# A change to a kernel

A Trainium2 kernel in raw Bass. Each change is traced through the code before it is run; then its result is given, and at the end why.

## The inputs

From the reference program:

~~~python
D_MODEL = 1024
BATCH = 1
SEQ = 128
DEPTH = 2
DEC_BATCH = 1
DEC_SEQ = 1024
PAST_LEN = 128
GRID_W = 64
HEAD_DIM = 64
ROPE_PAIRS = HEAD_DIM // 4
ROPE_THETA = 10000.0
Q_BLOCK = 128
EPS = 1e-6
DA_HEADS = 4
DA_VDIM = 2 * HEAD_DIM
DA_QK_W = DA_HEADS * 2 * HEAD_DIM
DA_W = DA_HEADS * DA_VDIM
ML_HEADS = 4
ML_DIM = 128
ML_W = ML_HEADS * ML_DIM
ML_CHUNK = 128
N_GATES = 2 * 2 * ML_HEADS
EVEN_WIDTHS = (DA_QK_W, DA_QK_W, DA_W, ML_W, ML_W, ML_W, ML_W, N_GATES)
EVEN_IN = 2 * DA_QK_W + DA_W + 4 * ML_W + N_GATES
MIX_W = DA_W + ML_W
GQA_Q_HEADS = 16
GQA_KV_HEADS = 4
GQA_GROUP = GQA_Q_HEADS // GQA_KV_HEADS
ODD_WIDTHS = (GQA_Q_HEADS * HEAD_DIM, GQA_KV_HEADS * HEAD_DIM, GQA_KV_HEADS * HEAD_DIM)
ODD_IN = (GQA_Q_HEADS + 2 * GQA_KV_HEADS) * HEAD_DIM
D_FF = -(-8 * D_MODEL // (3 * 256)) * 256
N_EVEN = (DEPTH + 1) // 2
N_ODD = DEPTH // 2
F32 = jnp.float32
kernel_name = 'hybrid_flow_diffattn_mlstm_gqa_step'
~~~

The reference program's inputs, by name, type and shape:

~~~text
x_prompt: float32 [1, 128, 1024]
x_sample: float32 [1, 1024, 1024]
c: float32 [1, 1024]
cache_da_k: float32 [1, 1, 128, 4, 2, 64]
cache_da_v: float32 [1, 1, 128, 4, 128]
state_mlstm_C: float32 [1, 1, 2, 4, 128, 128]
state_mlstm_n: float32 [1, 1, 2, 4, 128]
state_mlstm_m: float32 [1, 1, 2, 4]
cache_gqa_k: float32 [1, 1, 128, 4, 64]
cache_gqa_v: float32 [1, 1, 128, 4, 64]
c_ctx: float32 [1024]
norm1: float32 [2, 1024]
norm2: float32 [2, 1024]
w_mod: float32 [2, 1024, 6144]
b_mod: float32 [2, 6144]
w_in_even: float32 [1, 1024, 3600]
b_gate_even: float32 [1, 2, 2, 4]
qk_gain_even: float32 [1, 2, 2, 64]
lam_even: float32 [1, 4, 64]
da_norm_even: float32 [1, 128]
ml_norm_even: float32 [1, 128]
w_out_even: float32 [1, 1024, 1024]
w_in_odd: float32 [1, 1024, 1536]
qk_gain_odd: float32 [1, 2, 64]
w_out_odd: float32 [1, 1024, 1024]
w_ffn_in: float32 [2, 1024, 5632]
w_ffn_out: float32 [2, 2816, 1024]
~~~

## The kernel

This version passes the check below. Parts that the changes do not touch are left out, as marked.

~~~python
from contextlib import ExitStack
import numpy as np
import concourse.bass as bass
from concourse import mybir
F32 = mybir.dt.float32
F32R = mybir.dt.float32r
ACT = mybir.ActivationFunctionType
ALU = mybir.AluOpType
AX = mybir.AxisListType
P = 128
D = 1024
KB = D // P
NT = 9
# ... lines 14 to 19 left out
UNITS = 6
# ... lines 21 to 26 stand in the diff
ML_D = 128
# ... lines 28 to 30 left out
_SIZES = [("ident", P), ("mask_fwd", P), ("mask_bwd", P), ("cos", NL * 32), ("sin", NL * 32),
# ... lines 32 to 40 left out
class Link:
    def __init__(self, eng, sem, base=0):
        self.eng, self.sem, self.base, self.n = eng, sem, base, 0
# ... lines 44 to 47 left out
class Program:
    def __init__(self, nc, t):
        self.nc, self.t = nc, t
        self.stack = ExitStack()
        self.sems, self.counting, self.cleared = [], [], []
        self.n_buf = 0
    def sem(self, name):
        if self.cleared:
            handle = self.cleared.pop()
        else:
            handle = self.stack.enter_context(self.nc.semaphore(name + f"_{len(self.sems)}"))
            self.sems.append(handle)
        self.counting.append(handle)
        return handle
    def clear_semaphores(self):
        handles = self.counting
        self.counting = []
        self.cleared += handles
        with self.nc.Block() as block:
            @block.sync
            def _(sync):
                for h in handles[0::4]:
                    sync.sem_clear(h)
            @block.scalar
            def _(act):
                for h in handles[1::4]:
                    act.sem_clear(h)
            @block.vector
            def _(dve):
                for h in handles[2::4]:
                    dve.sem_clear(h)
            @block.gpsimd
            def _(pool):
                for h in handles[3::4]:
                    pool.sem_clear(h)
    def sb(self, stack, name, shape, dt=F32):
        self.n_buf += 1
        return stack.enter_context(self.nc.sbuf_tensor(f"{name}_{self.n_buf}", shape, dt))
    def ps(self, stack, name, shape):
        self.n_buf += 1
        return stack.enter_context(self.nc.psum_tensor(f"{name}_{self.n_buf}", shape, F32))
# ... lines 89 to 91 left out
    def load_parameters(self):
        nc = self.nc
        loaded, own, silu = self.sem("par_loaded"), self.sem("par_vector"), self.sem("par_scalar")
        lam = self.par("lam").rearrange("p (a b) -> p a b", a=4)
        with ExitStack() as s:
# ... lines 97 to 99 left out
            with nc.Block() as block:
# ... lines 101 to 104 left out
                def _(act):
# ... lines 106 to 108 left out
                    nc.scalar.activation(exps[:], dots[:], ACT.Exp).then_inc(silu, 1)
                @block.vector
                def _(dve):
                    link = Link(dve, own)
                    dve.wait_ge(loaded, 16)
                    link(nc.vector.tensor_tensor(prod[:], lam[:, 0:4:2, :], lam[:, 1:4:2, :], ALU.mult))
                    link(nc.vector.tensor_reduce(dots[:], prod[:], AX.X, ALU.add))
                    dve.wait_ge(silu, 2)
                    link(nc.vector.memset(self.map_weight[:, 0:1], 1.0))
                    link(nc.vector.tensor_tensor(self.map_weight[:, 1:2], exps[:, 1:2], exps[:, 0:1], ALU.subtract))
                    link(nc.vector.tensor_scalar(self.map_weight[:, 1:2], self.map_weight[:, 1:2], -LAM_INIT, None, ALU.add))
                    link(nc.vector.tensor_scalar(self.par("da_norm"), self.par("da_norm"), 1.0 - LAM_INIT, None, ALU.mult))
                @block.gpsimd
                def _(pool):
# ... lines 123 to 135 stand in the diff
                n = i - self.first
                if n >= self.slots:
# ... lines 138 to 163 stand in the diff
        return nc.vector.scalar_tensor_tensor(out=self.norm_scale[layer][which][:], in0=self.mod[layer][:, 24 * which + 8:24 * which + 16, :],
                                              scalar=1.0, in1=gain[:, :, None].broadcast_to([P, KB, 2]), op0=ALU.add, op1=ALU.mult)
    class Ahead:
        def __init__(self, program, stack, name, pieces, width, sources):
            self.raw = program.sb(stack, name, [P, pieces, width])
            self.loaded = [program.sem(f"{name}_loaded{i}") for i in range(pieces)]
            self.sources = sources
# ... lines 171 to 177 stand in the diff
        first = layer == 0 and which == 0
        keep = layer == 1 and which == 0
        groups = [(0, 1), (1, 4), (5, 4)]
        items = [(t0, n, k) for t0, n in groups for k in range(KB)]
        loaded = [self.sem(f"x_loaded{t}") for t in range(NT)] if first else []
        stored = self.sem("x_stored")
        squared, rms, normed, turned = (self.sem(f"norm_{x}") for x in ("squared", "rms", "normed", "turned"))
        scaled, split, rpow, gate_turned, gate_read = (self.sem(f"norm_{x}") for x in ("scaled", "split", "pow", "gate_turned", "gate_read"))
        x = self.x
        NB, NH = 4, 3
        mod_own = self.sem("norm_mod_own")
        with ExitStack() as s:
            xn = self.sb(s, "x_normed", [P, NT, D])
            ss = self.sb(s, "x_squares", [P, NT])
            rstd = self.sb(s, "x_rstd", [P, NT])
            h = self.sb(s, "h_scaled", [P, NH, 512])
# ... lines 194 to 201 stand in the diff
                    if first:
                        for t in range(NT):
                            sync.dma_start(x[:, t], self.t["x"][:, t]).then_inc(loaded[t], 16)
                        pieces.load(sync, MOD_FIRST)
                    if ahead is not None:
                        ahead.start(sync)
                    if keep:
                        sync.dma_start(self.t["x_kept"], x[:]).then_inc(stored, 16)
                        sync.wait_ge(stored, 16)
                @block.scalar
                def _(act):
                    def squares(group):
                        t0, cnt = group
                        for t in range(t0, t0 + cnt):
                            if first:
                                act.wait_ge(loaded[t], 16)
                            nc.scalar.activation(xn[:, t], x[:, t], ACT.Square, accum_out=ss[:, t:t + 1]).then_inc(squared, 1)
                    def scale_and_shift(which_group):
                        for n in range(which_group * KB, (which_group + 1) * KB):
                            t0, cnt, k = items[n]
                            act.wait_ge(turned, n + 1)
                            if n >= NH:
                                act.wait_ge(split, 2 * (n - NH + 1))
                            c = 0 if t0 == 0 else 1
                            nc.scalar.activation(h[:, n % NH, 0:cnt * P], bank[:, n % NB, 0:cnt * P], ACT.Identity,
                                                 scale=scale[:, k, c:c + 1], bias=shift[:, k, c:c + 1]).then_inc(scaled, 1)
                    squares(groups[0])
# ... lines 229 to 234 stand in the diff
                        squares(groups[2])
# ... lines 236 to 243 left out
                def _(dve):
                    def normalise(i):
                        t0, cnt = groups[i]
                        dve.wait_ge(squared, t0 + cnt)
                        nc.vector.tensor_scalar(ss[:, t0:t0 + cnt], ss[:, t0:t0 + cnt], 1.0 / D, EPS, ALU.mult, ALU.add).then_inc(rms, 1)
# ... lines 249 to 251 left out
                    def split_parts(which_group):
                        for n in range(which_group * KB, (which_group + 1) * KB):
# ... lines 254 to 256 left out
                            nc.vector.tensor_copy(hi, h[:, n % NH, 0:cnt * P]).then_inc(split, 1)
                            dve.wait_ge(split, 2 * n + 1)
                            nc.vector.tensor_tensor(self.lo[k // 4][:, k % 4, t0 * P:(t0 + cnt) * P], h[:, n % NH, 0:cnt * P],
                                                    hi.bitcast(F32), ALU.subtract).then_inc(split, 1)
                    if gate_out is not None:
                        for n in range(4):
                            dve.wait_ge(gate_turned, n + 1)
                            nc.vector.tensor_copy(gate_out[:, n // 2, 512 * (n % 2):512 * (n % 2) + 512], gbank[:, n]).then_inc(gate_read, 1)
                    normalise(0)
# ... lines 266 to 273 stand in the diff
                    if not first:
# ... lines 275 to 278 left out
                def _(pe):
                    for n in range(4 if gate_out is not None else 0):
                        for j in range(4):
                            k = 4 * (n % 2) + j
# ... lines 283 to 289 stand in the diff
                        if n >= NB:
                            pe.wait_ge(scaled, n - NB + 1)
                        for j in range(cnt):
                            mm = nc.tensor.transpose(bank[:, n % NB, j * P:(j + 1) * P],
                                                     xn[:, t0 + j, k * P:(k + 1) * P], self.ident)
                        mm.then_inc(turned, 1)
    def gate_rows(self, layer, which, out, ahead):
        nc = self.nc
        gate = self.mod[layer][:, 24 * which + 16:24 * which + 24, :]
        turned, read, read_odd = self.sem("gate_turned"), self.sem("gate_read"), self.sem("gate_read_odd")
# ... lines 300 to 323 left out
    def project(self, weights, chunks, out=None, residual=None, normed=(), ahead=None):
        nc = self.nc
        RAW = 2 if residual is None else 1
# ... lines 327 to 329 left out
        OB = NT if out is not None else 2
        squared, summed, powed, scaled, gained, roped, own = (self.sem("qk_" + x) for x in
            ("squared", "summed", "pow", "scaled", "gained", "roped", "vector"))
        stored = [self.sem(f"tile_stored{i}") for i in range(OB)]
# ... lines 334 to 345 left out
        with ExitStack() as s:
            raw = self.sb(s, "w_raw", [P, RAW, 4 * 512]) if ahead is None else ahead.raw
# ... lines 348 to 350 left out
            if normed:
# ... lines 352 to 354 left out
                total = self.sb(s, "qk_sums", [P, 8])
# ... lines 356 to 358 left out
            with nc.Block() as block:
                @block.sync
                def _(sync):
# ... lines 362 to 365 left out
                    if residual is not None:
                        src = self.t["x"] if residual["first"] else self.t["x_kept"]
# ... lines 368 to 471 left out
                def _(dve):
# ... lines 473 to 511 left out
                    def body(c, parity, again):
# ... lines 513 to 524 left out
                        for t in range(NT):
# ... lines 526 to 528 left out
                            else:
                                cols = slice(c * 512, (c + 1) * 512)
                                slot = (c * NT + t) % OB
# ... lines 532 to 543 left out
        loaded, raw = ahead.loaded, ahead.raw
# ... lines 545 to 548 left out
        stored = self.sem("y_stored")
# ... lines 550 to 590 left out
                        def turn(j):
                            u, nxt = TURN[j]
                            if nxt:
                                act.wait_ge(up_sum if u % 2 else gate_sum, g * 2 + u // 2 + 1)
                            elif not first:
                                act.wait_ge(y_sum, g * 18)
                            make(g * (UNITS // RAW) + (4 + j) // RAW + 1, (4 + j) % RAW, u)
# ... lines 598 to 710 left out
        RING = 4
# ... lines 712 to 801 left out
            def __init__(self, t, h, ctx):
                self.t, self.h, self.ctx = t, h, ctx
                self.groups, self.blocks = (1, 1) if ctx else (3, 3)
                self.chunks, self.width = (1, P) if ctx else (3, CW)
                self.n = t * M + h
                self.s = self.n * 2 if ctx else (t - 1) * (6 * M) + (2 * M + 6 * h)
                self.bank = (2 * h if ctx else 6 * h) % 4
                self.tr = self.n if ctx else (t - 1) * (3 * M) + (M + 3 * h)
                self.ring = h if ctx else M + 3 * h
                self.slot = h % 2
# ... lines 812 to 865 left out
                    def load(t, h):
                        heads = src[0, t] if isinstance(t, int) else src[0, bass.ds(t, 1)].rearrange("a p x -> p (a x)")
                        heads = heads[:, P * h:P * h + P].rearrange("p (m d) -> p m d", d=HD)
                        for j in range(2):
                            sync.dma_start(qd[:, h, :, j], heads).then_inc(q_loaded[h], 16)
# ... lines 871 to 936 left out
                    def turn(v, i):
                        if v is None or i >= v.groups:
                            return
                        if i == 0:
                            pe.wait_ge(mixed, v.n + 1)
                        if not (v.ctx and v.h < 2):
                            pe.wait_ge(pt_lo, v.tr + (i - 1))
                        for b in range(v.blocks):
                            k = i * v.blocks + b
                            mm = nc.tensor.transpose(tbank[:, (v.ring + i) % 2, b * P:(b + 1) * P],
                                                     first_map[:, v.slot, k * P:(k + 1) * P], self.ident)
                        mm.then_inc(pt_turned, 1)
# ... lines 949 to 1114 left out
    def grouped_queries(self, src, keys, values):
# ... lines 1116 to 1126 left out
            def __init__(self, t, g, ctx):
                self.t, self.g, self.ctx = t, g, ctx
                self.blocks = 1 if ctx else NB
                self.chunks, self.width = (1, P) if ctx else (3, CW)
                self.n = t * M + g
                self.heads = self.n * M
                self.s = self.n * M if ctx else (t - 1) * (3 * M * M) + (M * M + 3 * M * g)
                self.tr = self.n if ctx else (t - 1) * (M * NB) + (M + NB * g)
                self.ring = g if ctx else M + NB * g
                self.sums = self.n * M if ctx else (t - 1) * (3 * M * M) + (M * M + 3 * M * g)
                self.slot = g % 2
# ... lines 1138 to 1162 left out
        with ExitStack() as s2:
# ... lines 1164 to 1180 left out
            with nc.Block() as block:
                @block.sync
                def _(sync):
                    def load(t, g):
                        heads = src[g // 2, t] if isinstance(t, int) else src[g // 2, bass.ds(t, 1)].rearrange("a p x -> p (a x)")
                        heads = heads[:, 256 * (g % 2):256 * (g % 2) + 256].rearrange("p (h d) -> p h d", d=HD)
                        for j in range(2):
                            sync.dma_start(qd[:, g, :, j], heads).then_inc(q_loaded[g], 16)
# ... lines 1189 to 1195 left out
                def _(pool):
# ... lines 1197 to 1211 left out
                    def split_output(w):
                        pool.wait_ge(o_read, w.n + 1)
                        cols = slice(w.t * P, (w.t + 1) * P) if isinstance(w.t, int) else bass.ds(w.t * P, P)
                        half, mine = w.g // 2, slice(2 * w.g % 4, 2 * w.g % 4 + 2)
# ... lines 1216 to 1226 left out
                def _(pe):
# ... lines 1228 to 1250 left out
                    def turn(v, i, nxt):
                        if v is None or i >= v.blocks:
                            return
                        if i == 0:
                            pe.wait_ge(scaled, v.heads + M)
                            if nxt is not None:
                                pe.wait_ge(q_lo, nxt.n + 1)
                        bank_free(v, i)
                        for m in range(M):
                            mm = nc.tensor.transpose(tbank[:, (v.ring + i) % 3, m * P:(m + 1) * P],
                                                     probs[:, v.slot, m, i * P:(i + 1) * P], self.ident)
                        mm.then_inc(pt_turned, 1)
# ... lines 1263 to 1317 left out
                def _(act):
# ... lines 1319 to 1321 left out
                    def exps(x, m, w):
                        act.wait_ge(m_done, x.heads + m + 1)
                        for c in range(x.chunks):
                            if m == 0 and w is not None:
                                act.wait_ge(pt_turned, w.tr + (1 if w.ctx else 3 * c + 3))
                            nc.scalar.activation(probs[:, x.slot, m, c * x.width:(c + 1) * x.width],
                                                 sbank[:, (m * x.chunks + c) % 4, 0:x.width], ACT.Exp,
                                                 bias=nb[:, m % 2:m % 2 + 1], scale=-1.0,
# ... lines 1330 to 1367 left out
                def _(dve):
# ... lines 1369 to 1396 left out
                    def take_output(w):
# ... lines 1398 to 1401 left out
                        nc.vector.tensor_tensor(oT[HD:P], obank[0:HD, 1:M:2], low_part[:, 1:M:2], ALU.add).then_inc(o_read, 1)
                    def step(x, v, w, nxt):
# ... lines 1404 to 1415 left out
                            take_output(w)
# ... lines 1417 to 1429 stand in the diff
            wg_lo = self.sb(s, "gate_weights_lo", [P, KB * P], F32R)
# ... lines 1431 to 1436 left out
            mp = self.sb(s, "m_before", [R, NT])
# ... lines 1438 to 1444 stand in the diff
                    link = Link(dve, own)
# ... lines 1446 to 1452 left out
                    bias = self.par("b_gate")
# ... lines 1454 to 1487 left out
                    for t in range(NT):
                        dve.wait_ge(cols_turned, t + 1)
                        src = cb[:, t % 2, 0:NQ * R].rearrange("p (q r) -> p q r", q=NQ)
                        nc.vector.tensor_copy(self.gate_cols[:, t, :, 0, :], src[:, :, 0:4])
                        nc.vector.tensor_copy(self.gate_cols[:, t, :, 1, :], src[:, :, 32:36]).then_inc(cols_read, 1)
                @block.scalar
                def _(act):
                    act.wait_ge(loaded, 16)
                    nc.scalar.activation(wg_hi[:], wg[:], ACT.Copy).then_inc(w_hi, 1)
                    act.wait_ge(own, self.n_abs)
# ... lines 1498 to 1505 stand in the diff
                    pool.memset(m[:], 0.0)
                    pool.memset(row[:], 0.0).then_inc(row_zero, 1)
# ... lines 1508 to 1514 stand in the diff
                    sync.wait_ge(stored, 32)
                @block.tensor
                def _(pe):
                    pe.wait_ge(w_lo, 1)
                    for k in range(KB):
                        wh, wl = wg_hi[:, k * P:(k + 1) * P], wg_lo[:, k * P:(k + 1) * P]
                        for w, tokens in ((wh, self.hi), (wh, self.lo), (wl, self.hi)):
                            for n in range(3):
# ... lines 1523 to 1529 stand in the diff
                            pe.wait_ge(cols_read, t - 1)
# ... lines 1531 to 1537 stand in the diff
        s = ExitStack()
        kk = self.sb(s, "ml_k", [P, NT, H * W])
        vv = self.sb(s, "ml_v", [P, NT, H, AUG])
        qT = self.sb(s, "ml_qT", [P, NT, H * P])
# ... lines 1542 to 1549 stand in the diff
        with ExitStack() as s2:
            q = self.sb(s2, "ml_q", [P, 2, H * W])
            kT = self.sb(s2, "ml_kT", [P, 2, H * P])
            qb = self.ps(s2, "ml_q_bank", [P, 2, 512])
            kb = self.ps(s2, "ml_k_bank", [P, 2, 512])
            sb_ = self.ps(s2, "ml_s_bank", [P, 2, 512])
            with nc.Block() as block:
                @block.sync
                def _(sync):
                    for t in range(NT):
                        if t >= 2:
                            sync.wait_ge(turned, t - 1)
                        sync.dma_start(q[:, t % 2], src[3, t]).then_inc(q_loaded[t % 2], 16)
                        sync.dma_start(kk[:, t], src[4, t]).then_inc(q_loaded[t % 2], 16)
# ... lines 1564 to 1570 stand in the diff
                    pool.memset(vv[:, :, :, W:AUG], 1.0)
# ... lines 1572 to 1576 left out
                def _(pe):
# ... lines 1578 to 1586 left out
                    for t in range(NT):
# ... lines 1588 to 1591 left out
                        for h in range(H):
                            cols = slice(h * P, (h + 1) * P)
                            nc.tensor.transpose(qb[:, t % 2, cols], q[:, t % 2, cols], self.ident)
                            mm = nc.tensor.transpose(kb[:, t % 2, cols], kk[:, t, cols], self.ident)
# ... lines 1596 to 1609 stand in the diff
                        dve.wait_ge(turned, t + 1)
# ... lines 1611 to 1623 left out
        with ExitStack() as s2:
# ... lines 1625 to 1638 left out
            halves = lambda x: x.rearrange("p (a b) e -> p a b e", a=2)
# ... lines 1640 to 1644 left out
            def over_turns(body):
                for i, turn in enumerate(turns):
                    body(turn, turns[i + 1] if i + 1 < 2 * NT else None, turns[i - 1] if i > 0 else None)
            with nc.Block() as block:
                @block.sync
                def _(sync):
                    sync.wait_ge(state_done, 2)
# ... lines 1652 to 1658 stand in the diff
                        if not first:
# ... lines 1660 to 1675 left out
                    def add(n, d, tile, first):
# ... lines 1677 to 1693 left out
                def _(pe):
# ... lines 1695 to 1701 left out
                    def body(turn, nxt, last):
# ... lines 1703 to 1705 left out
                        if not first:
# ... lines 1707 to 1711 left out
                                                      start=True, stop=True)
# ... lines 1713 to 1719 stand in the diff
                            mm = nc.tensor.matmul(ab[:, h // 2, h % 2, 0:AUG], pt[:, d, h * P:(h + 1) * P], v(h), start=True, stop=True)
# ... lines 1721 to 1723 left out
                            pe.wait_ge(state_done, n)
# ... lines 1725 to 1731 stand in the diff
                def _(act):
                    def weights(n, d, tile, first):
                        act.wait_ge(arg_done, n + 1)
                        for h in range(H):
                            cols = slice(h * P, (h + 1) * P)
                            nc.scalar.activation(wt[:, d, cols], arg[:, d, cols], ACT.Exp, bias=col[:, d, A, h:h + 1]).then_inc(w_done, 1)
# ... lines 1738 to 1743 stand in the diff
                def _(dve):
                    def weight_arg(n, d, tile, first):
                        mask = self.par("mask_fwd" if d == 0 else "mask_bwd")
                        dve.wait_ge(r_turned, n + 1)
                        nc.vector.scalar_tensor_tensor(out=arg[:, d].rearrange("p (h t) -> p h t", h=H), in0=rb[:].rearrange("p (h t) -> p h t", h=H),
                                                       scalar=-1.0, in1=mask[:, None, :].broadcast_to([P, H, P]),
                                                       op0=ALU.mult, op1=ALU.add).then_inc(arg_done, 1)
# ... lines 1751 to 1753 left out
                    def body(turn, nxt, last):
# ... lines 1755 to 1774 left out
                        nc.vector.tensor_tensor(hn[:, d], num[:, :, 0:W], den[:, 2, :, None].broadcast_to([P, H, W]), ALU.mult).then_inc(h_turn, 1)
                        dve.wait_ge(upd_done, n + 1)
                        upd = ub[:, :, :, 0:AUG]
                        if first:
                            nc.vector.tensor_copy(halves(CT[:, d]), upd).then_inc(state_done, 1)
                        else:
                            dve.wait_ge(pool_state, n - 1)
                            nc.vector.tensor_tensor(halves(CT[:, d]), halves(CT[:, d]), upd, ALU.add).then_inc(state_done, 1)
                    weight_arg(*turn_of(0, 0))
# ... lines 1784 to 1790 stand in the diff
        with ExitStack() as s2:
# ... lines 1792 to 1797 stand in the diff
                    for t in range(NT):
# ... lines 1799 to 1806 stand in the diff
                        mine = slice(t * H, (t + 1) * H)
# ... lines 1808 to 1811 left out
                        pool.tensor_tensor(gate, gate, self.par("ml_norm")[:, None, :].broadcast_to([P, H, W]), ALU.mult).then_inc(gained, 1)
                @block.scalar
                def _(act):
                    for t in range(NT):
                        nc.scalar.activation(ST[:, t], hs[:, t].rearrange("p h w -> p (h w)"), ACT.Square).then_inc(squared, 1)
                    for t in range(NT):
                        act.wait_ge(o_loaded[t % RING], 16 * (t // RING + 1))
                        nc.scalar.activation(og[:, t % RING], og[:, t % RING], ACT.Sigmoid).then_inc(sig, 1)
                        if t > 0:
# ... lines 1821 to 1826 stand in the diff
                @block.vector
                def _(dve):
                    link = Link(dve, own)
                    def mean_squares(t):
# ... lines 1831 to 1833 left out
                        nc.vector.tensor_scalar(st[:, 1, mine], st[:, 0, mine], 1.0 / W, EPS, ALU.mult, ALU.add).then_inc(summed, 1)
# ... lines 1835 to 1840 left out
                    for t in range(NT):
# ... lines 1842 to 1845 left out
                        link(nc.vector.tensor_tensor(hs[:, t], hs[:, t], r[:, :, None].broadcast_to([P, H, W]), ALU.mult))
                        dve.wait_ge(gained, t + 1)
                        nc.vector.tensor_tensor(hs[:, t].rearrange("p h w -> p (h w)"), hs[:, t].rearrange("p h w -> p (h w)"), og[:, t % RING],
                                                ALU.mult).then_inc(ready, 1)
# ... lines 1850 to 1858 stand in the diff
                    dve.wait_ge(mod_own, 5)
                @block.tensor
                def _(pe):
                    for t in range(NT):
                        pe.wait_ge(ready, t + 1)
                        if t >= 2:
                            pe.wait_ge(lo_done, t - 1)
# ... lines 1866 to 1874 stand in the diff
        self.params = self.sb(s, "params", [P, N_PAR])
        self.ident = self.par("ident")
        self.silu_cond = self.sb(s, "silu_cond", [P, 2 * KB])
# ... lines 1878 to 1880 left out
        self.mod = [self.sb(s, f"mod{i}", [P, 48, 2]) for i in range(2)]
        self.norm_scale = [[self.sb(s, f"norm_scale{i}{j}", [P, KB, 2]) for j in range(2)] for i in range(2)]
        self.hi, self.lo = [None, None], [None, None]
        with s:
# ... lines 1885 to 1891 stand in the diff
                    with ExitStack() as s3:
# ... lines 1893 to 1907 stand in the diff
                self.clear_semaphores()
                self.norm(1, 0)
            gain = self.par("gain_odd")
            self.project(t["w_in_odd"], 3, out=t["mixer_in"],
# ... lines 1912 to 1919 left out
    def half_layer(self, layer, w_out, first):
        with ExitStack() as s:
            gate = self.sb(s, "gate_tokens", [P, 2, D])
            ahead = self.Ahead(self, s, "w_raw", 1, 4 * 512, [w_out[0, 0]])
            self.gate_rows(layer, 0, gate, ahead)
            self.project(w_out, 2, residual=dict(gate=gate, first=first), ahead=ahead)
        with ExitStack() as s:
            gate = self.sb(s, "gate_tokens", [P, 2, D])
            ahead = self.Ahead(self, s, "ff_raw", 2, D, [self.t["w_ffn"][layer, 0, u] for u in range(2)])
            self.norm(layer, 1, gate_out=gate, ahead=ahead)
            self.feed_forward(layer, gate, ahead)
_IN = ["par", "x", "w_mod", "w_in_even", "w_gates", "w_out_even", "w_in_odd", "w_out_odd", "w_ffn",
# ... lines 1932 to 1938 stand in the diff
    f = lambda x: np.ascontiguousarray(x, dtype=np.float32)
    cols = {}
    n = np.arange(P)
    cols["ident"] = np.eye(P)
# ... lines 1943 to 1967 left out
    def halves(w):
# ... lines 1969 to 2008 left out
~~~

## The check

Each version is built for the chip and then run in the instruction-level simulator with its race detector on. The run must end, and the outputs must be finite and agree with the reference within bounds. A version can fail by a data race, a semaphore race, a deadlock, NaN or inf, wrong values, a read of memory that it has not written, or a refusal by the build. The simulator fills memory that was never written with NaN and refuses most reads of bytes that still belong to an earlier tile. The race detector takes semaphore waits and drains, with what follows from them, as order. Queue order serves between TensorE's matmuls and transposes, except in the row-tile case below; on another engine it does not order a compute instruction's write after an earlier compute instruction's read, whatever the distance. It also counts as data races, when nothing orders them, two engines on one PSUM bank and 32-partition quadrant, reads included; two matmuls from different row tiles of one tiling mode into one bank and quadrant; and two Pool instructions in which different Q7 cores both read or both write the same 16 partitions, the cores being counted from each operand's start partition. A wait on an engine's compute instruction covers its earlier compute instructions. Most reads of SBUF or PSUM bytes last written under another tensor's name are refused, padding included.

## Change 1, to the kernel above

~~~diff
--- before.py
+++ after.py
@@ -21,6 +21,7 @@
 N_MOD = 6 * D
 MOD_PIECES = N_MOD // 256
 MOD_FIRST = 8
+MOD_GATES = 12
 EPS = 1e-6
 LAM_INIT = 0.2
 ML_H = 4
@@ -123,13 +124,18 @@
                     pool.memset(self.minus_half[:], -0.5)
                     pool.memset(self.minus_one[:], -1.0)
     class ModulationPieces:
-        def __init__(self, program, stack, name, slots, first, end):
-            self.program, self.slots, self.first, self.end = program, slots, first, end
+        def __init__(self, program, stack, name, slots, first, end, rows, sums=None):
+            self.program, self.slots, self.first, self.end, self.rows, self.sums = program, slots, first, end, rows, sums
+            self.banks = len(rows)
             self.raw = program.sb(stack, name, [P, slots, 2048])
+            self.row = program.sb(stack, name + "_row", [2, 2, 256])
             self.loaded = [program.sem(f"{name}_loaded{i}") for i in range(slots)]
-            self.used = program.sem(f"{name}_used")
-            self.n_loads = self.n_used = first
-            self.half = 0
+            self.used, self.row_read = program.sem(name + "_used"), program.sem(name + "_row_read")
+            self.turned = program.sem(name + "_turned") if sums is not None else None
+            self.stored = [program.sem(f"{name}_stored{i}") for i in range(2)] if sums is None else []
+            self.n_loads = first
+            self.n_steps = self.n_copies = 0
+            self.total = end - first
         def load(self, sync, end):
             w = self.program.t["w_mod"]
             for i in range(self.n_loads, min(end, self.end)):
@@ -138,26 +144,55 @@
                     sync.wait_ge(self.used, n - self.slots + 1)
                 sync.dma_start(self.raw[:, n % self.slots], w[i // MOD_PIECES, i % MOD_PIECES]).then_inc(self.loaded[n % self.slots], 16)
             self.n_loads = max(self.n_loads, min(end, self.end))
-        def multiply(self, pe, acc, blocks):
+        def turn(self, pe, n):
+            nc = self.program.nc
+            pe.wait_ge(self.row_read, n + 1)
+            for b in range(2):
+                mm = nc.tensor.matmul(self.sums[:, 2 * n + b], self.row[:, n % 2, b * P:(b + 1) * P], self.program.ident[0:2, 0:2],
+                                      start=True, stop=True)
+            mm.then_inc(self.turned, 1)
+        def multiply(self, pe, halves):
             nc = self.program.nc
             silu = self.program.silu_cond[:].rearrange("p (c k) -> p k c", c=2)
-            for _ in range(blocks):
-                i, b = self.n_used, self.half
-                n = i - self.first
-                if b == 0:
-                    pe.wait_ge(self.loaded[n % self.slots], 16 * (n // self.slots + 1))
-                out = acc[:, i // MOD_PIECES, 2 * (i % MOD_PIECES) + b]
-                for k in range(KB):
-                    at = k * 256 + b * P
-                    mm = nc.tensor.matmul(out, self.raw[:, n % self.slots, at:at + P], silu[:, k], start=(k == 0), stop=(k == KB - 1))
-                if b == 1:
+            for _ in range(min(halves, 2 * self.total - self.n_steps)):
+                n, half = self.n_steps // 2, self.n_steps % 2
+                slot = n % self.slots
+                if half == 0:
+                    pe.wait_ge(self.loaded[slot], 16 * (n // self.slots + 1))
+                    if n >= self.banks:
+                        pe.wait_ge(self.row_read, n - self.banks + 1)
+                for k in range(4 * half, 4 * half + 4):
+                    mm = nc.tensor.matmul(self.rows[n % self.banks][0:2, 0:256], silu[:, k], self.raw[:, slot, k * 256:(k + 1) * 256],
+                                          start=(k == 0), stop=(k == KB - 1))
+                if half == 1:
                     mm.then_inc(self.used, 1)
-                    self.n_used += 1
-                self.half = 1 - b
-    def finish_modulation(self, acc, layer, a, b):
+                    if self.sums is not None and n > 0:
+                        self.turn(pe, n - 1)
+                    if self.sums is not None and n == self.total - 1:
+                        self.turn(pe, n)
+                self.n_steps += 1
+        def wait_stored(self, engine):
+            for i in range(2):
+                engine.wait_ge(self.stored[i], 16 * ((self.total + 1 - i) // 2))
+        def copy_rows(self, act, pieces):
+            nc = self.program.nc
+            for _ in range(min(pieces, self.total - self.n_copies)):
+                n = self.n_copies
+                act.wait_ge(self.used, n + 1)
+                if n >= 2 and self.sums is not None:
+                    act.wait_ge(self.turned, n - 1)
+                if n >= 2 and self.sums is None:
+                    act.wait_ge(self.stored[n % 2], 16 * (n // 2))
+                nc.scalar.activation(self.row[:, n % 2], self.rows[n % self.banks][0:2, 0:256], ACT.Copy).then_inc(self.row_read, 1)
+                if self.sums is None:
+                    act.wait_ge(self.row_read, n + 1)
+                    i = self.first + n
+                    nc.scalar.dma_start(self.program.t["mod_rows"][:, 2 * i * P:2 * (i + 1) * P], self.row[:, n % 2]).then_inc(self.stored[n % 2], 16)
+                self.n_copies += 1
+    def finish_modulation(self, layer, a, b, sums):
         nc = self.nc
         bias = self.par("b_mod")[:, layer * 48 + a:layer * 48 + b]
-        return nc.vector.tensor_tensor(self.mod[layer][:, a:b], acc[:, layer, a:b], bias[:, :, None].broadcast_to([P, b - a, 2]), ALU.add)
+        return nc.vector.tensor_tensor(self.mod[layer][:, a:b], sums, bias[:, :, None].broadcast_to([P, b - a, 2]), ALU.add)
     def norm_scales(self, layer, which):
         nc = self.nc
         gain = self.par(("norm1", "norm2")[which])[:, layer * KB:(layer + 1) * KB]
@@ -171,7 +206,7 @@
         def start(self, sync):
             for i, source in enumerate(self.sources):
                 sync.dma_start(self.raw[:, i], source).then_inc(self.loaded[i], 16)
-    def norm(self, layer, which, gate_out=None, ahead=None, mod_sums=None):
+    def norm(self, layer, which, gate_out=None, ahead=None):
         nc = self.nc
         scale, shift = self.norm_scale[layer][which], self.mod[layer][:, 24 * which:24 * which + 8, :]
         gate = self.mod[layer][:, 24 * which + 16:24 * which + 24, :]
@@ -194,8 +229,9 @@
             bank = self.ps(s, "x_turned", [P, NB, 512])
             gbank = self.ps(s, "gate_turned", [P, 4, 512]) if gate_out is not None else None
             if first:
-                acc = mod_sums
-                pieces = self.ModulationPieces(self, s, "mod_raw", 3, 0, MOD_FIRST)
+                row_banks = self.ps(s, "mod_row_banks", [P, 2, 512])
+                sums = self.ps(s, "mod_sums", [P, 2 * MOD_FIRST, 2])
+                pieces = self.ModulationPieces(self, s, "mod_raw", 3, 0, MOD_FIRST, [row_banks[:, 0], row_banks[:, 1]], sums)
             with nc.Block() as block:
                 @block.sync
                 def _(sync):
@@ -229,6 +265,7 @@
                     squares(groups[1])
                     if first:
                         squares(groups[2])
+                        pieces.copy_rows(act, MOD_FIRST)
                         act.wait_ge(mod_own, 2)
                     scale_and_shift(0)
                     if not first:
@@ -266,8 +303,8 @@
                     normalise(1)
                     if first:
                         normalise(2)
-                        dve.wait_ge(pieces.used, MOD_FIRST)
-                        self.finish_modulation(acc, 0, 0, 2 * MOD_FIRST).then_inc(mod_own, 1)
+                        dve.wait_ge(pieces.turned, MOD_FIRST)
+                        self.finish_modulation(0, 0, 2 * MOD_FIRST, sums[:]).then_inc(mod_own, 1)
                         dve.wait_ge(mod_own, 1)
                         self.norm_scales(0, 0).then_inc(mod_own, 1)
                     split_parts(0)
@@ -283,7 +320,7 @@
                             mm = nc.tensor.transpose(gbank[:, n, j * P:(j + 1) * P], gate[:, k, n // 2:n // 2 + 1].to_broadcast([P, P]), self.ident)
                         mm.then_inc(gate_turned, 1)
                     if first:
-                        pieces.multiply(pe, acc, 2 * MOD_FIRST)
+                        pieces.multiply(pe, 2 * MOD_FIRST)
                     for n, (t0, cnt, k) in enumerate(items):
                         if k == 0:
                             pe.wait_ge(normed, t0 + cnt)
@@ -1417,13 +1454,14 @@
                         probs_lo(v, 3)
                     queries_lo(Unit(0, 0, True), None)
                     over_steps(dve, step)
-    def mlstm_gates(self, acc):
+    def mlstm_gates(self):
         nc = self.nc
         R = 36
         loaded, w_hi, w_lo, product, own, act_own, cols_turned, cols_read, stored, row_zero = (
             self.sem("mg_" + x) for x in ("loaded", "w_hi", "w_lo", "product", "vector", "scalar", "cols_turned", "cols_read", "stored", "row_zero"))
         TC = TOK // 3
         NQ = 6
+        GATE_ROWS = 7
         with ExitStack() as s:
             wg = self.sb(s, "gate_weights", [P, KB * P])
             wg_hi = self.sb(s, "gate_weights_hi", [P, KB * P], F32R)
@@ -1438,7 +1476,7 @@
             row = self.sb(s, "gate_rows", [R, NQ, TOK])
             gb = self.ps(s, "gate_banks", [P, 3, 512])
             cb = self.ps(s, "col_bank", [P, 2, 512])
-            pieces = self.ModulationPieces(self, s, "mod_raw_gates", 4, MOD_FIRST, MOD_FIRST + 12)
+            pieces = self.ModulationPieces(self, s, "mod_raw_gates", 4, MOD_FIRST, MOD_FIRST + MOD_GATES, [self.mod_row_bank])
             with nc.Block() as block:
                 @block.vector
                 def _(dve):
@@ -1498,8 +1536,11 @@
                     nc.scalar.activation(ef[:], ef[:], ACT.Exp).then_inc(act_own, 1)
                     act.wait_ge(act_own, 1)
                     nc.scalar.activation(ef[:], ef[:], ACT.Ln, bias=1.0).then_inc(act_own, 1)
+                    pieces.copy_rows(act, GATE_ROWS)
                     act.wait_ge(own, self.n_rows)
                     nc.scalar.activation(row[:, 2:NQ], row[:, 2:NQ], ACT.Exp).then_inc(act_own, 1)
+                    pieces.copy_rows(act, MOD_GATES)
+                    pieces.wait_stored(act)
                 @block.gpsimd
                 def _(pool):
                     pool.memset(bsum[:], 0.0)
@@ -1508,7 +1549,7 @@
                 @block.sync
                 def _(sync):
                     sync.dma_start(wg[:], self.t["w_gates"]).then_inc(loaded, 16)
-                    pieces.load(sync, MOD_FIRST + 12)
+                    pieces.load(sync, MOD_FIRST + MOD_GATES)
                     sync.wait_ge(own, self.n_rows)
                     sync.dma_start(self.t["new_m"][0:4, :], m[0:4, P - 1:P]).then_inc(stored, 16)
                     sync.dma_start(self.t["new_m"][4:8, :], m[32:36, 0:1]).then_inc(stored, 16)
@@ -1523,7 +1564,7 @@
                                 mm = nc.tensor.matmul(gb[:, n, 0:TC], w, tokens[k // 4][:, k % 4, n * TC:(n + 1) * TC],
                                                       start=(k == 0 and w is wh and tokens is self.hi), stop=(k == KB - 1 and w is wl))
                     mm.then_inc(product, 1)
-                    pieces.multiply(pe, acc, 24)
+                    pieces.multiply(pe, 2 * MOD_GATES)
                     pe.wait_ge(act_own, 3)
                     for t in range(NT):
                         if t >= 2:
@@ -1531,7 +1572,7 @@
                         for i in range(NQ):
                             mm = nc.tensor.transpose(cb[:, t % 2, i * R:(i + 1) * R], row[:, i, t * P:(t + 1) * P], self.ident[0:R, 0:R])
                         mm.then_inc(cols_turned, 1)
-    def mlstm(self, src, acc):
+    def mlstm(self, src):
         nc = self.nc
         H, W = ML_H, ML_D
         A, RR, WI, EM, WS, DEC = range(6)
@@ -1542,8 +1583,8 @@
         ST = self.sb(s, "ml_scores", [P, NT, H * P])
         hs = self.sb(s, "ml_h", [P, NT, H, W])
         CT = self.sb(s, "ml_state", [P, 2, H, AUG])
-        A0, A1, A2, A3 = MOD_FIRST + 12, MOD_FIRST + 15, MOD_FIRST + 33, 2 * MOD_PIECES
-        pieces = self.ModulationPieces(self, s, "mod_raw_scan", 4, A0, A3)
+        A0, A1 = MOD_FIRST + MOD_GATES, 2 * MOD_PIECES
+        pieces = self.ModulationPieces(self, s, "mod_raw_scan", 4, A0, A1, [self.mod_row_bank])
         q_loaded = [self.sem(f"mq_loaded{i}") for i in range(2)]
         v_loaded, k_scaled = self.sem("mv_loaded"), self.sem("mk_scaled")
         turned, q_read, k_read, scored, s_read = (self.sem("mq_" + x) for x in ("turned", "q_read", "k_read", "scored", "s_read"))
@@ -1564,7 +1605,7 @@
                         sync.dma_start(vv[:, t, :, 0:W], src[5, t].rearrange("p (h e) -> p h e", h=H)).then_inc(v_loaded, 16)
                         if t == 2:
                             pieces.load(sync, A0 + 4)
-                    pieces.load(sync, A0 + 7)
+                    pieces.load(sync, A0 + 9)
                     sync.wait_ge(v_loaded, 16 * NT)
                 @block.gpsimd
                 def _(pool):
@@ -1596,14 +1637,16 @@
                         mm.then_inc(turned, 1)
                         if t > 0:
                             scores(t - 1)
-                        if t > 2:
-                            pieces.multiply(pe, acc, 1)
+                        if t > 3:
+                            pieces.multiply(pe, 2)
                     scores(NT - 1)
                 @block.scalar
                 def _(act):
                     for t in range(NT):
                         act.wait_ge(turned, t + 1)
                         nc.scalar.activation(qT[:, t], qb[:, t % 2], ACT.Copy).then_inc(q_read, 1)
+                        if t > 3:
+                            pieces.copy_rows(act, 1)
                 @block.vector
                 def _(dve):
                     for t in range(NT):
@@ -1652,7 +1695,7 @@
                     sync.dma_start(self.t["new_state"], CT[:]).then_inc(state_out, 16)
                     sync.wait_ge(state_out, 16)
                     sync.dma_start(CT[:], self.t["state"]).then_inc(state_in, 16)
-                    pieces.load(sync, A2 + 4)
+                    pieces.load(sync, A1)
                 @block.gpsimd
                 def _(pool):
                     def stage(n, d, tile, first):
@@ -1713,7 +1756,7 @@
                             mm.then_inc(inter_done, 1)
                         if nxt is not None:
                             turn_r(*nxt)
-                        pieces.multiply(pe, acc, 1)
+                        pieces.multiply(pe, 3 if n < 2 else 1)
                         v = lambda h: vv[:, bass.ds(tile, 1), h, :].rearrange("p a e -> p (a e)")
                         pe.wait_ge(pt_done, n + 1)
                         for h in range(H):
@@ -1725,7 +1768,7 @@
                         for h in range(H):
                             mm = nc.tensor.matmul(ub[:, h // 2, h % 2, 0:AUG], kw[:, d, h * P:(h + 1) * P], v(h), start=True, stop=True)
                         mm.then_inc(upd_done, 1)
-                        pieces.multiply(pe, acc, 1)
+                        pieces.multiply(pe, 1)
                     turn_r(*turn_of(0, 0))
                     over_turns(body)
                 @block.scalar
@@ -1738,6 +1781,7 @@
                     def body(turn, nxt, last):
                         if nxt is not None:
                             weights(*nxt)
+                        pieces.copy_rows(act, 2 if turn[0] < 2 else 1)
                     weights(*turn_of(0, 0))
                     over_turns(body)
                 @block.vector
@@ -1784,7 +1828,8 @@
                     weighted_scores(*turn_of(0, 0))
                     over_turns(body)
         RING = 4
-        mod_own = self.sem("mo_mod")
+        REST = 2 * (A1 - MOD_FIRST)
+        mod_own, rest_loaded, rest_turned = (self.sem("mo_mod_" + x) for x in ("vector", "loaded", "turned"))
         o_loaded = [self.sem(f"mo_loaded{i}") for i in range(RING)]
         own, squared, summed, powed, sig, gained, ready, turned, hi_done, lo_done = (self.sem("mo_" + x) for x in
             ("vector", "squared", "summed", "pow", "sigmoid", "gained", "ready", "turned", "hi", "lo"))
@@ -1792,6 +1837,8 @@
             og = self.sb(s2, "ml_gate", [P, RING, H * W])
             st = self.sb(s2, "ml_stats", [P, 3, NT * H])
             bank = self.ps(s2, "ml_turned", [P, 2, 512])
+            mod_rest = self.sb(s2, "mod_rest", [REST, 2, P])
+            rest = self.ps(s2, "mod_rest_turned", [P, 2, REST])
             with nc.Block() as block:
                 @block.sync
                 def _(sync):
@@ -1799,8 +1846,9 @@
                         if t >= RING:
                             sync.wait_ge(ready, t - RING + 1)
                         sync.dma_start(og[:, t % RING], src[6, t]).then_inc(o_loaded[t % RING], 16)
-                        if t == RING - 1:
-                            pieces.load(sync, A3)
+                        if t == RING:
+                            pieces.wait_stored(sync)
+                            sync.dma_start(mod_rest[:], self.t["mod_rows"].rearrange("c (b x) -> b c x", x=P)[2 * MOD_FIRST:2 * A1]).then_inc(rest_loaded, 16)
                 @block.gpsimd
                 def _(pool):
                     for t in range(NT):
@@ -1821,6 +1869,8 @@
                             act.wait_ge(turned, t)
                             nc.scalar.activation(self.hi[1][:, :, (t - 1) * P:t * P], bank[:, (t - 1) % 2].rearrange("p (a b) -> p a b", a=4),
                                                  ACT.Copy).then_inc(hi_done, 1)
+                        if t < 3:
+                            pieces.copy_rows(act, 1)
                     act.wait_ge(turned, NT)
                     nc.scalar.activation(self.hi[1][:, :, (NT - 1) * P:NT * P], bank[:, (NT - 1) % 2].rearrange("p (a b) -> p a b", a=4),
                                          ACT.Copy).then_inc(hi_done, 1)
@@ -1850,9 +1900,11 @@
                         if t > 0:
                             low(t - 1)
                     low(NT - 1)
-                    dve.wait_ge(pieces.used, A3 - A0)
-                    self.finish_modulation(acc, 0, 2 * MOD_FIRST, 48).then_inc(mod_own, 1)
-                    self.finish_modulation(acc, 1, 0, 48).then_inc(mod_own, 1)
+                    dve.wait_ge(rest_turned, 1)
+                    split = 48 - 2 * MOD_FIRST
+                    sums = rest[:].rearrange("p c b -> p b c")
+                    self.finish_modulation(0, 2 * MOD_FIRST, 48, sums[:, 0:split]).then_inc(mod_own, 1)
+                    self.finish_modulation(1, 0, 48, sums[:, split:REST]).then_inc(mod_own, 1)
                     dve.wait_ge(mod_own, 2)
                     for layer, which in ((0, 1), (1, 0), (1, 1)):
                         self.norm_scales(layer, which).then_inc(mod_own, 1)
@@ -1866,9 +1918,13 @@
                         for h in range(H):
                             mm = nc.tensor.transpose(bank[:, t % 2, h * P:(h + 1) * P], hs[:, t, h], self.ident)
                         mm.then_inc(turned, 1)
-                        if pieces.n_used < A3:
-                            pieces.multiply(pe, acc, 2)
-                    pieces.multiply(pe, acc, 2 * (A3 - pieces.n_used))
+                        if t < 3:
+                            pieces.multiply(pe, 2)
+                        if t == RING + 2:
+                            pe.wait_ge(rest_loaded, 16)
+                            for c in range(2):
+                                mm = nc.tensor.transpose(rest[:, c, 0:REST], mod_rest[:, c], self.ident[0:REST, 0:REST])
+                            mm.then_inc(rest_turned, 1)
         s.close()
     def build(self):
         nc, s, t = self.nc, self.stack, self.t
@@ -1885,7 +1941,7 @@
             self.load_parameters()
             self.tokens(s, 1)
             with ExitStack() as s1:
-                mod_sums = self.ps(s1, "mod_sums", [P, 2, 48, 2])
+                self.mod_row_bank = self.ps(s1, "mod_row_bank", [P, 512])
                 self.gate_cols = self.sb(s1, "gate_cols", [P, NT, 6, 2, ML_H])
                 with ExitStack() as s2:
                     self.tokens(s2, 0)
@@ -1893,15 +1949,15 @@
                         ahead = self.Ahead(self, s3, "w_raw", 2, 4 * 512, [t["w_in_even"][0, h] for h in range(2)])
                         with ExitStack() as s4:
                             self.x = self.sb(s4, "x", [P, NT, D])
-                            self.norm(0, 0, ahead=ahead, mod_sums=mod_sums)
+                            self.norm(0, 0, ahead=ahead)
                         gain = self.par("gain_even")
                         self.project(t["w_in_even"], 7, out=t["mixer_in"], ahead=ahead,
                                      normed=[(8, gain[:, 0:2 * HD], 2 * HD), (8, gain[:, 2 * HD:4 * HD], 2 * HD)])
-                    self.mlstm_gates(mod_sums)
-                self.mlstm(t["mixer_in"], mod_sums)
+                    self.mlstm_gates()
+                self.mlstm(t["mixer_in"])
             self.tokens(s, 0)
+            self.clear_semaphores()
             self.attention(True, t["mixer_in"])
-            self.clear_semaphores()
             with ExitStack() as s1:
                 self.x = self.sb(s1, "x", [P, NT, D])
                 self.half_layer(0, t["w_out_even"], True)
@@ -1932,7 +1988,7 @@
        "cache_k_even", "cache_v_even", "cache_k_odd", "cache_v_odd", "state"]
 _OUT = [("y", (P, NT, D)), ("new_k_even", (P, 512)), ("new_v_even", (P, 512)), ("new_k_odd", (P, 256)),
         ("new_v_odd", (P, 256)), ("new_state", (P, 2, ML_H, AUG)), ("new_m", (8, 1))]
-_SCRATCH = [("mixer_in", (7, NT, P, 512)), ("x_kept", (P, NT, D))]
+_SCRATCH = [("mod_rows", (2, 2 * N_MOD)), ("mixer_in", (7, NT, P, 512)), ("x_kept", (P, NT, D))]
 def build_program(nc, tensors):
     Program(nc, tensors).build()
 def layout(i):
~~~

### Trace

1. The diff, in order.
   - `MOD_GATES = 12`.
   - `ModulationPieces` gains `row` [2,2,256], semaphores `row_read`, `turned` or `stored[2]`, and methods `turn`, `wait_stored`, `copy_rows`. `multiply` now makes rows of [2,256], four k blocks per half step.
   - `finish_modulation` takes `sums`.
   - `norm` (first) gets two row banks, one `mod_sums` bank and `copy_rows` on Scalar.
   - `mlstm_gates` and `mlstm` use `self.mod_row_bank` and write `mod_rows` in DRAM.
   - In `mlstm` the load ends become A0+9 and A1, and the halves per turn change. The last block reloads 80 rows as `mod_rest` and transposes them to `rest`.
   - `build` moves the first `clear_semaphores` ahead of `attention`. `_SCRATCH` gains `mod_rows`.

2. Operand legality. The new matmul has `silu[:, k]` [128,2] stationary and `raw` [128,256] moving, giving a [2,256] output of 1 KiB, inside one bank. `turn` contracts 2 partitions: `row` [2,128] against `ident[0:2, 0:2]` gives [128,2], equal to the row's transpose. Both start at partition 0. Copying PSUM to SBUF on Scalar in fp32 is legal. The DMA leaves from SBUF, never PSUM. `rest` is 2*80*4 = 640 bytes, one bank, and the transposes map [80,128] to [128,80] with an 80x80 identity. All are legal.

3. PSUM count. The first `norm` has `x_turned` 4, row banks 2, sums 1 and `mod_row_bank` 1, so 8 of 8; `gbank` is absent there. The last `mlstm` block has 2+1+1. The first `mlstm` block has 6+1, as before, since the old `mod_sums` (768 bytes) also took a bank. It fits.

4. SBUF. The fullest printed place is the first `norm`. Known parts are tokens (if each hi/lo is [P,4,1152]) 73,728, x and xn 73,728, h 6,144, `ahead` 16,384, raw 24,576 and `gate_cols` 1,728, together 196,288 bytes. The row adds 2,048. `_SIZES` is cut, so `params` cannot be totalled. Growth is 2 KiB, and a few KiB of parameters leave room under about 212,800.

5. Does the two-bank ring in `norm` race? PE piece n waits `row_read >= n-1` for n>=2, so copy n-2 has left that bank. Copy n waits `used >= n+1`. For n=2, Scalar overwrites `row[:, 0]` after `turned >= 1`, which is turn(0). Turn(n-1) waits `row_read >= n`. At the last piece, n=7, PE does turn(6) with `row_read >= 7`, then turn(7) with 8; copy 7 needs `turned >= 6`, given by turn(5) at piece 6. There is no cycle. Vector waits `turned >= 8`, after which PE never writes `sums`, so that bank has no pair of engines at once.

6. Does `start=True` harm `sums`? Each [P,2] output is a complete one-matmul group. The Trainium skill's PSUM page says `first_mm` clears bits, not data, so earlier columns stand. A row group split into halves has its bank to itself until `used`; intervening matmuls go to other banks.

7. Scalar order in `norm`: the three `squares`, then 8 copies, then `mod_own 2`. PE runs `multiply` before its transposes and needs only loads and copies. Vector needs `squared`, available first. It closes.

8. Gates block. One bank: piece n waits `row_read >= n`. Scalar copies 7, waits `own` at `n_rows`, does Exp, then copies the other 5. PE reaches piece 8 and stalls for copy 7, which needs the Vector rows; those need `product` (already issued) and Scalar's Ln (before the copies). Parts of that Vector code are cut, but printed `cols_turned` waits come after the rows. `wait_stored`: (13-0)//2 = 6 and (13-1)//2 = 6, times 16, matching 12 DMAs over two semaphores.

9. `row` against its DMA. Before copy n>=2: `stored[n%2] >= 16*(n//2)`; n=2 wants 16, n=11 wants 80, five earlier odd DMAs (1,3,5,7,9). One DMA per semaphore is in flight. The issue waits `row_read >= n+1`, so the copy has completed. This meets the DMA page's advice of one semaphore per in-flight slot.

10. Piece counts in `mlstm`: total 48-20 = 28. First block: t=4..8, 2 halves each, 5 pieces and 5 copies. Scan: turns 0 and 1 take 4 halves each, turns 2 to 17 take 2, so 40 halves, 20 pieces; copies 2*2+16 = 20. Last: 3 and 3. Sum 28 on both engines.

11. Loads. The first block loads n=0..8; n=8 waits `used >= 5`, reached at t=8. Scan turns 0 and 1 use pieces 5 to 8, all loaded before sync's `state_done >= 2`. Could piece 9 deadlock? It is needed in turn 2, after `state_done` 2, and its load waits `used >= 6`, already true. The last load, n=27, waits `used >= 24`, and the scan reaches 25.

12. Stall inside `multiply(pe, 3)` on turn 0: piece 6 waits `row_read >= 6`, that is copy 5. Scalar reaches it after `weights(1)`, which waits `arg_done >= 2`, from Vector's `weight_arg(1)`, which needs `r_turned >= 2`. PE issued `turn_r(*nxt)` just before, so that wait is met. If Vector placed `weight_arg(1)` behind this turn's output from PE, a cycle would form: PE's `pt` matmuls follow the multiply. Lines 1755 to 1774 are left out, so the place is not shown. Turn 1 has the same shape at piece 8. The printed code proves no cycle. From turn 2 on, the row wait depends on the previous body only.

13. First `mlstm` block: Scalar at t raises `q_read` before its copy, and PE at t+1 waits for the copy of t only after the transposes. It closes.

14. Last block. ACT copies 25, 26, 27 at t=0..2 after `sig` and `hi_done`; PE supplies `used` after the transposes of t. Ready(t+1) needs sig(t), which precedes the copy. PE t=2 needs `lo_done` 1, from `hi_done` 1, issued before copy 26 on Scalar. Sync at t=4 waits `stored` 14*16 = 224 each, then reloads; PE waits `rest_loaded` at t=6, not upstream of that. No cycle.

15. Layout. Piece i writes columns 256i to 256i+255. The reload takes blocks 16 to 95, 80 rows by 2 by 128. `split` = 32: layer 0 gets blocks 16..47, layer 1 gets 48..95. Gates pieces (8..19) were awaited by Scalar before its block ended; scan pieces are awaited by sync. Every byte read was written.

16. The moved clear. New semaphores before it number about ten, while attention's leave that span. Printed DMAs in it are awaited: piece loads by PE, `stored` by Scalar or sync, `rest_loaded` by PE. Attention then takes cleared handles, and the next clear comes before `norm(1, 0)`. The clears sit in their own Block, as at the other call.

17. Weighing: no printed fault remains. The riskiest new access is Scalar's read of the single row bank against the next piece's PE write; `pe.wait_ge(self.row_read, n - self.banks + 1)` closes it. What stays open is the unseen place of `weight_arg` (a possible deadlock) and the SBUF total. The forecast is a pass.

Verdict before the run: it passes the check (chance of passing: 79 in 100).

### Result

The version passed the check. It also gave the right result on a Trainium2 chip.

## Why change 1 passed

A near version failed with a semaphore race:

~~~text
SemaphoreRace: Activation (I-2841) waits for semaphore $170 mod_raw_gates_stored_70 >= 16, which can be met by Activation (I-2834) (incremented it to 16) and also by Activation (I-2838) (incremented it to 32): on hardware the wait may pass after either.
~~~

From that version to this one:

~~~diff
--- before.py
+++ after.py
@@ -133,5 +133,5 @@
             self.used, self.row_read = program.sem(name + "_used"), program.sem(name + "_row_read")
             self.turned = program.sem(name + "_turned") if sums is not None else None
-            self.stored = program.sem(name + "_stored") if sums is None else None
+            self.stored = [program.sem(f"{name}_stored{i}") for i in range(2)] if sums is None else []
             self.n_loads = first
             self.n_steps = self.n_copies = 0
@@ -172,4 +172,7 @@
                         self.turn(pe, n)
                 self.n_steps += 1
+        def wait_stored(self, engine):
+            for i in range(2):
+                engine.wait_ge(self.stored[i], 16 * ((self.total + 1 - i) // 2))
         def copy_rows(self, act, pieces):
             nc = self.program.nc
@@ -180,10 +183,10 @@
                     act.wait_ge(self.turned, n - 1)
                 if n >= 2 and self.sums is None:
-                    act.wait_ge(self.stored, 16 * (n - 1))
+                    act.wait_ge(self.stored[n % 2], 16 * (n // 2))
                 nc.scalar.activation(self.row[:, n % 2], self.rows[n % self.banks][0:2, 0:256], ACT.Copy).then_inc(self.row_read, 1)
                 if self.sums is None:
                     act.wait_ge(self.row_read, n + 1)
                     i = self.first + n
-                    nc.scalar.dma_start(self.program.t["mod_rows"][:, 2 * i * P:2 * (i + 1) * P], self.row[:, n % 2]).then_inc(self.stored, 16)
+                    nc.scalar.dma_start(self.program.t["mod_rows"][:, 2 * i * P:2 * (i + 1) * P], self.row[:, n % 2]).then_inc(self.stored[n % 2], 16)
                 self.n_copies += 1
     def finish_modulation(self, layer, a, b, sums):
@@ -1538,5 +1541,5 @@
                     nc.scalar.activation(row[:, 2:NQ], row[:, 2:NQ], ACT.Exp).then_inc(act_own, 1)
                     pieces.copy_rows(act, MOD_GATES)
-                    act.wait_ge(pieces.stored, 16 * MOD_GATES)
+                    pieces.wait_stored(act)
                 @block.gpsimd
                 def _(pool):
@@ -1845,5 +1848,5 @@
                         sync.dma_start(og[:, t % RING], src[6, t]).then_inc(o_loaded[t % RING], 16)
                         if t == RING:
-                            sync.wait_ge(pieces.stored, 16 * (A1 - A0))
+                            pieces.wait_stored(sync)
                             sync.dma_start(mod_rest[:], self.t["mod_rows"].rearrange("c (b x) -> b c x", x=P)[2 * MOD_FIRST:2 * A1]).then_inc(rest_loaded, 16)
                 @block.gpsimd
~~~

The near version broke at the reuse of `row[:, n % 2]`. Where `sums` is None, each copy is sent to `mod_rows` by a DMA, and copy n must not overwrite the half that DMA n-2 still reads. Two DMAs may be in flight together. `act.wait_ge(self.stored[n % 2], 16 * (n // 2))` keeps this right. Even and odd DMAs count apart, and each issue follows the wait for the previous DMA on its own semaphore, so copy 2 waits for 16 on `stored[0]`, which only DMA 0 can supply.

The near version had one semaphore and `act.wait_ge(self.stored, 16 * (n - 1))`. At n=2 that asks for 16 with DMAs 0 and 1 both outstanding. The message says the wait can be met by I-2834 (to 16) and also by I-2838 (to 32); these are likely DMAs 0 and 1.

The deciding rule is on the Trainium skill's DMA page: one semaphore per in-flight slot where a wait counts only some of the DMAs in flight together, since increments of several DMAs mix. By its account of engine count, a [2, 256] transfer would use k=2, so 14 of each 16 would arrive at once and 14+14 already passes 16 (not run). Copy 2 could then overwrite row data not yet sent. `wait_stored` asks for the full total of both semaphores, 96 each for 12 pieces and 224 each for 28.

The trace in hindsight. The forecast was right. Step 9 decided it: it found one DMA in flight per semaphore and recounted correctly (16 at n=2, 80 at n=11). Step 17 ranked the single row bank as the riskiest access, while the near version broke at the `stored` wait that step 9 had closed. Steps 8 and 12 rested partly on left-out Vector lines, and step 4 on an untotalled `params`. The result settles these: the build found space and the run ended without a deadlock.

To carry over. When a change lets two DMAs be in flight from a two-slot buffer, check that each slot has its own completion semaphore and that the reuse wait counts only that slot's DMAs, or else that every increment the wait does not count is ordered after the wait or after the increments it counts.
